# A change to a kernel

A Trainium2 kernel in raw Bass. Each change is traced through the code before it is run; then its result is given, and at the end why.

## The inputs

From the reference program:

~~~python
D_MODEL = 1024
BATCH = 1
SEQ = 256
DEPTH = 2
D_RNN = D_MODEL
N_LRU_BLOCKS = 8
LRU_BLOCK = D_RNN // N_LRU_BLOCKS
CONV_WIDTH = 4
CONV_PAD_LEFT = 1
LRU_C = 8.0
HEAD_DIM = 64
HEADS_PER_GROUP = 4
WINDOWS = (128, 512, 2048)
DILATIONS = (1, 4, 16)
N_GROUPS = len(WINDOWS)
N_ATT_HEADS = N_GROUPS * HEADS_PER_GROUP
ATT_WIDTH = N_ATT_HEADS * HEAD_DIM
ATT_OUT = HEADS_PER_GROUP * HEAD_DIM
ROT_DIM = HEAD_DIM // 4
ROPE_THETA = 500000.0
BAND_BLOCK = 64
N_BRANCHES = 2
IN_WIDTH = 2 * D_RNN + 3 * ATT_WIDTH + N_BRANCHES * D_MODEL
D_FF = 2816
N_EXPERTS = 8
TOP_K = 2
D_EXPERT = 3584
N_DENSE = (DEPTH + 1) // 2
N_MOE = DEPTH // 2
RMS_EPS = 1e-6
kernel_name = "hybrid_rglru_dilated_attn_moe_encoder"
_drawn_inputs = setup_inputs
def setup_inputs(seed: int = 0) -> dict:
    key = jax.random.key(seed)
    ks = jax.random.split(key, 24)
    f32 = jnp.float32
    def nrm(k, shape, fan_in):
        return jax.random.normal(k, shape, f32) * (fan_in ** -0.5)
    u = jax.random.uniform(ks[10], (DEPTH, 2, D_RNN), f32, 0.9, 0.999)
    a0 = u ** (1.0 / LRU_C)
    lru_lambda = jnp.log(a0) - jnp.log1p(-a0)
    return {
        "x": jax.random.normal(ks[0], (BATCH, SEQ, D_MODEL), f32),
        "norm_mix_g": 1.0 + 0.02 * jax.random.normal(ks[1], (DEPTH, D_MODEL), f32),
        "w_in": nrm(ks[2], (DEPTH, D_MODEL, IN_WIDTH), D_MODEL),
        "conv_w": nrm(ks[3], (DEPTH, CONV_WIDTH, D_RNN), CONV_WIDTH),
        "conv_b": 0.02 * jax.random.normal(ks[4], (DEPTH, D_RNN), f32),
        "w_rgate": nrm(ks[5], (DEPTH, 2, N_LRU_BLOCKS, LRU_BLOCK, LRU_BLOCK), LRU_BLOCK),
        "b_rgate": 0.02 * jax.random.normal(ks[6], (DEPTH, 2, D_RNN), f32),
        "w_igate": nrm(ks[7], (DEPTH, 2, N_LRU_BLOCKS, LRU_BLOCK, LRU_BLOCK), LRU_BLOCK),
        "b_igate": 0.02 * jax.random.normal(ks[8], (DEPTH, 2, D_RNN), f32),
        "lru_lambda": lru_lambda,
        "w_proj_lru": nrm(ks[11], (DEPTH, D_RNN, D_MODEL), D_RNN),
        "w_proj_att": nrm(ks[12], (DEPTH, ATT_OUT, D_MODEL), ATT_OUT),
        "w_out": nrm(ks[13], (DEPTH, D_MODEL, D_MODEL), D_MODEL),
        "norm_ffn_g": 1.0 + 0.02 * jax.random.normal(ks[14], (DEPTH, D_MODEL), f32),
        "w_dense_gate": nrm(ks[15], (N_DENSE, D_MODEL, D_FF), D_MODEL),
        "w_dense_up": nrm(ks[16], (N_DENSE, D_MODEL, D_FF), D_MODEL),
        "w_dense_down": nrm(ks[17], (N_DENSE, D_FF, D_MODEL), D_FF),
        "w_router": nrm(ks[18], (N_MOE, D_MODEL, N_EXPERTS), D_MODEL),
        "w_exp_gate": nrm(ks[19], (N_MOE, N_EXPERTS, D_MODEL, D_EXPERT), D_MODEL),
        "w_exp_up": nrm(ks[20], (N_MOE, N_EXPERTS, D_MODEL, D_EXPERT), D_MODEL),
        "w_exp_down": nrm(ks[21], (N_MOE, N_EXPERTS, D_EXPERT, D_MODEL), D_EXPERT),
        "final_norm_g": 1.0 + 0.02 * jax.random.normal(ks[22], (D_MODEL,), f32),
    }
def setup_inputs(seed=0):
    import zlib
    import numpy as np
    out = dict(_drawn_inputs(seed))
    spreads = {}
    factors = {'b_rgate': 3.326, 'b_igate': 2.945, 'final_norm_g': 2.824}
    for name, (base, spread) in spreads.items():
        noise = np.random.default_rng([zlib.crc32(name.encode()), seed]).standard_normal(out[name].shape)
        drawn = base * np.exp(spread * noise) if base else spread * noise
        out[name] = __import__('jax').numpy.asarray(drawn.astype(out[name].dtype))
    for name, factor in factors.items():
        out[name] = (out[name] * factor).astype(out[name].dtype)
    return out
~~~

## The kernel

This version passes the check below. Parts that the changes do not touch are left out, as marked.

~~~python
from collections import deque
from contextlib import ExitStack
import numpy as np
import concourse.bass as bass
from concourse import mybir
F32 = mybir.dt.float32
F32R = mybir.dt.float32r
I32 = mybir.dt.int32
ALU = mybir.AluOpType
ACT = mybir.ActivationFunctionType
AX = mybir.AxisListType
P = 128
D = 1024
KT = D // P
T = 256
TB = T // P
DEPTH = 2
CB = 512
HEADS, SLOTS, GROUPS, DH = 12, 4, 3, 64
QK = 2 * HEADS * DH
VW = HEADS * DH
WINDOWS, DILATIONS = (128, 512, 2048), (1, 4, 16)
UNITS = TB * SLOTS
PAIRS = UNITS // 2
KEYS = T + 2 * P
RES = 4
F_DENSE, F_EXP, EXPERTS = 2816, 3584, 8
EPS = 1e-6
SCALE = DH ** -0.5
NEG = -1e30
PART = 2048
HALF = PART // 2
R = 6
H = 4
LAG = 3
MIXER = ([(("x", n), "n", i) for i in range(2) for n in range(2)]
# ... lines 37 to 41 left out
DSTEPS = F_DENSE // CB
STRIP = 32
GROUPS_E = 3
CAP = STRIP * GROUPS_E
LANES = P // STRIP
UNITS_E = 2
LANE_W = F_EXP // (UNITS_E * LANES)
UNIT_W = LANES * LANE_W
UNIT_TILES = LANE_W // STRIP
UNIT_PARTS = 2 * KT
def dense_order():
    out = []
    for c in range(DSTEPS + 1):
        kind, parts = ("n", 2) if c < DSTEPS else ("h", 1)
        step = [((w, c), kind, i) for w in ("gate", "up") for i in range(parts)]
        out += sorted(step, key=lambda part: part[2]) if c == 0 else step
        if c:
            out += [(("down", c - 1, n), "n", 0) for n in range(2)]
    return out[:-1] + [(("down", DSTEPS, 0), "s", 0)] + out[-1:]
def expert_order():
    out = [("in", u, kt + k, m) for u in range(UNITS_E) for kt in range(0, KT, 2) for m in range(2) for k in range(2)]
    return out + [("down", d) for d in range(UNITS_E * UNIT_TILES // 2)]
E_ORDER = expert_order()
E_PARTS = len(E_ORDER)
N_IN = E_ORDER.index(("down", 0))
N_DOWN = E_PARTS - N_IN
AT_COMBINE = [2, 2, 4, 4]
WHOLE = N_DOWN // 4 * 4
HID_TURNS = TB * (P // STRIP) ** 2
PUT_OFF = 3
E_TURNS = 4
TURNED_G = GROUPS_E * (P // STRIP)
SLOW = 2
SETS = 4
ROW_ACT = 12
ROW_DVE = 5
BY_GROUP = (2, 0, 1)
def schedule():
    steps = []
    def norm_half(k, n):
        steps.extend([("xg", k, n), ("sq", k, n)])
# ... lines 83 to 87 left out
        def at(gap, *what):
            side.setdefault(gap, []).extend(what)
# ... lines 90 to 155 left out
            def turns(name, half):
                c = name[1] - 1
                if c < 0 or c == DSTEPS - 1 or name[0] == "down":
                    at_ = None
                else:
                    at_ = half + 4 * (name[0] == "up")
                out = [("tt", L, c, g) for g in {0: (0, 1), 1: (2,), 2: (3,), 3: (4, 5), 4: (6,), 5: (7,)}.get(at_, ())]
                return out + [("tc", L, c)] * (at_ == 5)
# ... lines 164 to 184 left out
STEPS = schedule()
# ... lines 186 to 218 left out
HALF_AT, LAST_HALF, PAIR, FREED, KIND, TURN, N_TURN, N_HALF, HIGHS = tables()
STATIC_PARTS = N_HALF // 2
assert E_PARTS % SLOW == 0 and LANE_W % STRIP == 0 and UNIT_W <= PART
WIDE = R + H
def wide_ring():
    loads = [(STATIC_PARTS + R - 1 - i) // R for i in range(R)] + [0] * (WIDE - R)
    place, value = [], []
    for m in range(EXPERTS * E_PARTS):
        p = (STATIC_PARTS + m) % R if m < R else m if m < WIDE else place[m - WIDE]
        loads[p] += 1
        place.append(p)
        value.append(16 * loads[p])
    return place, value, loads
PLACE, LANDED_AT, LOADS = wide_ring()
C_ID, C_IOTA, C_BEFORE, C_ONES = 0, P, 2 * P, 3 * P
C_MASK = 4 * P
C_COS = C_MASK + TB * KEYS
C_SIN = C_COS + TB * 8
C_LOW = C_SIN + TB * 8
C_END = C_LOW + EXPERTS * EXPERTS
V_CONVW = 0
V_CONVB = V_CONVW + DEPTH * 4 * KT
V_BR = V_CONVB + DEPTH * KT
V_BI = V_BR + DEPTH * 2 * KT
V_LAM = V_BI + DEPTH * 2 * KT
V_ROUTER = V_LAM + DEPTH * 2 * KT
V_END = V_ROUTER + KT * EXPERTS
def build(nc, stream, e_in, e_down, gates_w, x_in, norms, consts_in, vecs_in, out, tokens, table):
    with ExitStack() as ctx:
        def keep(name, shape, dt=F32, into=ctx):
            return into.enter_context(nc.sbuf_tensor(name, shape, dt))
        def sem(name):
            return ctx.enter_context(nc.semaphore(name))
# ... lines 252 to 262 left out
        xn = keep("xn", [P, TB, D])
        gain = keep("gain", [P, D])
        const = keep("const", [P, C_END])
        vec = keep("vec", [P, V_END])
        NC = DEPTH * 2 * KT
# ... lines 268 to 344 left out
        bank = [ctx.enter_context(nc.psum_tensor(f"bank{i}", [P, CB], F32)) for i in range(4)]
        mid = ctx.enter_context(nc.psum_tensor("mid", [P, 2, CB], F32))
        turn = [ctx.enter_context(nc.psum_tensor(f"turn{i}", [P, CB], F32)) for i in range(2)]
        sT = xn[:, :, :].rearrange("p b d -> p (b d)")[:, 0:4 * N_DOWN * STRIP].rearrange(
            "p (s d t) -> p s d t", s=4, d=N_DOWN)
        early = [bank[0][:, :], bank[1][:, :], bank[2][:, :]]
        late = [bank[3][:, :], mid[:, 0, :], mid[:, 1, :]]
        def acc(p, b):
            return mid[:, b, :] if p == 2 else bank[2 * p + b][:, :]
# ... lines 354 to 356 left out
        before = const[:, C_BEFORE:C_BEFORE + P]
# ... lines 358 to 368 left out
        ms, sd, rstd = (small[:, 2 * i:2 * i + 2] for i in range(3))
# ... lines 370 to 398 left out
        rstd_ready = sem("inverse_deviation_ready")
# ... lines 400 to 451 left out
        g_full = sem("gather_full")
        g_ready = sem("gathered")
# ... lines 454 to 457 left out
        summed = sem("output_added")
        row_act = sem("output_rows_scalar_steps")
        row_dve = sem("output_rows_vector_steps")
        row_blank = sem("output_rows_blank")
        row_stored = sem("output_rows_stored")
        pick_s = sem("pick_steps")
        pick_ready = sem("picks_ready")
        pick_landed = [sem(f"pick_landed{i}") for i in range(2 * TB)]
        picked_added = sem("picked_added")
        zeroed = sem("zeroed")
        out_sem = sem("out_landed")
        final_sum = sem("final_squares_summed")
        idle_s = sem("root_table_fetched")
        done = sem("final_ready")
        def product_done(eng, key):
            eng.wait_ge(used, LAST_HALF[key])
        def bank_full(eng, idx):
            eng.wait_ge(turned, idx + 1)
        def bank_read(eng, idx):
            eng.wait_ge(turn_free[idx % 2], idx // 2 + 1)
        def split_hi(act, h):
            part = h // 2
            if h == 0:
                act.wait_ge(first_landed, 16)
            elif h % 2 == 0 or h == 1:
                act.wait_ge(landed[part % R], 16 * (part // R + 1))
            if h >= H:
                act.wait_ge(used, h - H + 1)
            lo = (h % 2) * HALF
            n = CB if h == 0 else HALF
            nc.scalar.activation(w_hi[:, h % H, 0:n], raw[:, part % R, lo:lo + n],
                                 ACT.Copy).then_inc(hi_ready, 1)
        def split_lo(dve, h):
            part = h // 2
            lo = (h % 2) * HALF
            dve.wait_ge(hi_ready, h + 1)
            nc.vector.tensor_tensor(w_lo[:, h % H, :], raw[:, part % R, lo:lo + HALF],
                                    w_hi[:, h % H, :].bitcast(F32), ALU.subtract).then_inc(lo_ready, 1)
        def half_of(key, part):
            return HALF_AT[key, part]
        def scans_done(L, d, hf):
            return (L * 2 + d) * KT + 4 * (hf + 1)
        def evac_value(key, n=0):
            return FREED[key][n] + TB
        def evacuated(eng, key, n=0):
            eng.wait_ge(pair_free[PAIR[key][n]], evac_value(key, n))
        def mid_before(L, use):
            lru = min(use, 8)
            at_ = use - lru
            return L * (8 + PAIRS) + use, L * (8 * 4 + UNITS) + 4 * lru + 2 * at_
        def by_residue(a):
            return a.rearrange("p n (j r) -> p n r j", r=RES)
        def xslice(n):
            return slice(n * CB, (n + 1) * CB)
        gain_row, ones_row = qk[0:1, 0, 0:D], qk[0:1, 1, 0:P]
        def x_done(eng, k, n, b):
            L = (k - 1) // 2
            if k == 0:
                eng.wait_ge(s_x[n], 16)
                return
            if k % 2:
                key = (L, ("out", n))
            else:
                key = (L, ("down", DSTEPS, 0) if n == 0 else ("down", DSTEPS - 1, 1))
            eng.wait_ge(pair_free[PAIR[key][0]], FREED[key][0] + b + 1)
        U0 = N_HALF
        E_LAST = EXPERTS * E_PARTS
        ROUNDS = [0, EXPERTS, 2 * EXPERTS + 1]
        def each_expert(eng, pas):
            if pas == 0:
                for e in range(EXPERTS):
                    yield e
            else:
                with eng.Fori(0, EXPERTS) as e:
                    yield e
        FETCHES = [0, EXPERTS - 1, 2 * EXPERTS - 1]
        ENDS = ((0, 0, early[0]), (1, 0, early[1]), (0, 1, early[2]), (1, 1, late[0]))
        def column(e):
            return slice(e, e + 1) if type(e) is int else bass.ds(e, 1)
        def is_first(pas, e):
            return pas == 0 and type(e) is int and e == 0
        def is_last(pas, e):
            return pas == 0 and type(e) is int and e == EXPERTS - 1
        def outputs_from(pas):
            return (-EXPERTS, 1, EXPERTS + 2)[pas]
        def turns_from(pas):
            return E_TURNS * outputs_from(pas)
        def seven(pas, e):
            return pas == 0 and not is_last(pas, e)
        def gT_of(pas, e):
            return gTs[e % 2] if pas == 0 else gTs[0]
        def weights_of(pas, i, e):
            if pas:
                return raw[:, i % SLOW, :]
            if e or i >= R:
                return wide[:, PLACE[e * E_PARTS + i], :]
            return raw[:, PLACE[i], :]
        def set_of(n):
            n = n % SETS
            return (sums_a, sums_w)[n // (SETS // 2)][:, n % (SETS // 2), :, :]
        def part_landed(eng, pas, i, e):
            if pas == 0:
                m = e * E_PARTS + i
                eng.wait_ge(landed[PLACE[m]], LANDED_AT[m])
            else:
                p = i % SLOW
                eng.wait_ge(landed[p], 16 * (LOADS[p] + (pas - 1) * E_LAST // SLOW + i // SLOW + 1)
                            + e * (16 * E_PARTS // SLOW))
        def expert_part(i, e):
            if E_ORDER[i][0] == "in":
                return e_in[e * N_IN + i, :, :], UNIT_W
            return e_down[e * N_DOWN + (i - N_IN), :, :], PART
        block = ctx.enter_context(nc.Block())
        @block.sync
        def _(sp):
            def load(slot_, part):
                sp.dma_start(raw[:, slot_, :], stream[part, :, :]).then_inc(landed[slot_], 16)
            def load_x(n):
                sp.dma_start(x[:, :, xslice(n)], x_in.rearrange("(b p) d -> p b d", p=P)[:, :, xslice(n)]
                             ).then_inc(s_x[n], 16)
            load_x(0)
            sp.dma_start(raw[:, 0, 0:HALF], stream[0, :, 0:HALF]).then_inc(first_landed, 16)
            sp.dma_start(raw[:, 0, HALF:PART], stream[0, :, HALF:PART]).then_inc(landed[0], 16)
            load_x(1)
            for i in range(1, R):
                load(i, i)
            with sp.Fori(1, STATIC_PARTS // R) as j:
                for i in range(R):
                    sp.wait_ge(lo_ready, 2 * R * j + 2 * (i + 1) - 2 * R)
                    load(i, j * R + i)
            for part in range(STATIC_PARTS // R * R, STATIC_PARTS):
                sp.wait_ge(lo_ready, 2 * (part - R + 1))
                load(part % R, part)
            def load_expert(place, slot_, i, e):
                source, w = expert_part(i, e)
                sp.dma_start(place[:, slot_, 0:w], source).then_inc(landed[slot_], 16)
            for m in range(R):
                sp.wait_ge(lo_ready, 2 * (STATIC_PARTS + m - R + 1))
                load_expert(raw, PLACE[m], m, 0)
            def expert_loads(u0):
                with sp.Fori(0, EXPERTS - 1) as e:
                    for i in range(E_PARTS):
                        sp.wait_ge(used, u0 + i + 1 + e * E_PARTS)
                        if i + SLOW < E_PARTS:
                            load_expert(raw, i % SLOW, i + SLOW, e)
                        else:
                            load_expert(raw, i % SLOW, i + SLOW - E_PARTS, e + 1)
                for i in range(E_PARTS - SLOW):
                    sp.wait_ge(used, u0 + E_LAST - E_PARTS + i + 1)
                    load_expert(raw, i % SLOW, i + SLOW, EXPERTS - 1)
            for m in range(R, E_LAST):
                sp.wait_ge(used, U0 if m < WIDE else U0 + m - WIDE + 1)
                load_expert(wide, PLACE[m], m % E_PARTS, m // E_PARTS)
            sp.wait_ge(route_ready, 1)
            n = sp.value_load(most_i[0:1, 0:1], min_val=0, max_val=T)
            with sp.If(n > CAP):
                for pas in (1, 2):
                    for i in range(SLOW):
                        sp.wait_ge(used, U0 + pas * E_LAST)
                        load_expert(raw, i, i, 0)
                    expert_loads(U0 + pas * E_LAST)
            for b in range(TB):
                for n in range(2):
                    sp.wait_ge(done, 2 * b + n + 1)
                    sp.dma_start(out[b * P:(b + 1) * P, xslice(n)], xn[:, b, xslice(n)]).then_inc(out_sem, 16)
            sp.wait_ge(out_sem, 16 * 2 * TB)
        @block.gpsimd
        def _(pool):
            def load_gain(k):
                pool.dma_start(gain[:, :], norms[k:k + 1, :].to_broadcast([P, D])).then_inc(s_gain, 16)
            pool.wait_ge(landed[R - 1], 16)
            pool.dma_start(wg[:, :, :, :, :].rearrange("p a b n d -> p (a b n d)"),
                           gates_w[0, :, :]).then_inc(s_wg, 16)
            pool.dma_start(const[:, P:C_END], consts_in[:, P:C_END]).then_inc(s_const, 16)
            for s in STEPS:
                if s[0] == "xg" and s[2] == 1:
                    pool.wait_ge(xn_ready, 2 * TB * (s[1] + 1))
                    load_gain(s[1] + 1)
                elif s == ("evac", 0, ("out", 0)):
                    product_done(pool, (0, ("att", 0)))
                    pool.dma_start(wg[:, :, :, :, :].rearrange("p a b n d -> p (a b n d)"),
                                   gates_w[1, :, :]).then_inc(s_wg, 16)
            pool.wait_ge(ms_ready, 2 * DEPTH)
            nc.gpsimd.memset(slot[:, :, :], -1.0).then_inc(blank, 1)
            nc.gpsimd.memset(share[:, :, :], 0.0).then_inc(blank, 1)
            nc.gpsimd.memset(selT[:, :].bitcast(F32), 0.0).then_inc(selT_ready, 1)
            for n in range(2):
                nc.gpsimd.memset(spare[:, 2 * n:2 * n + 2, :], 0.0).then_inc(selT_ready, 1)
            pool.wait_ge(s_gain, 16 * 2 * DEPTH)
            pool.wait_ge(xs_ready, 2 * TB)
            pool.dma_start(tokens.rearrange("(b p) d -> p b d", p=P), xs[:, :, :]).then_inc(stored, 16)
            nc.gpsimd.memset(y_rows[:, :], 0.0).then_inc(row_blank, 1)
            pool.wait_ge(row_blank, 1)
            pool.dma_start(table[0:1, :], y_rows[0:1, :]).then_inc(row_stored, 16)
            pool.wait_ge(stored, 16)
            def fetch(n, e):
                pool.wait_ge(index_ready, n + 1 + e)
                nc.gpsimd.indirect_dma_start(fetched[0:CAP, :], None, tokens,
                                             bass.IndirectOffsetOnAxis(ap=index[0:CAP, 0:1], axis=0)).then_inc(rows_landed, 16)
            for e in range(EXPERTS - 1):
                if e:
                    pool.wait_ge(g_turned, TURNED_G * e)
                fetch(FETCHES[0], e)
                pool.wait_ge(row_dve, ROW_DVE * (e + 1))
                pool.dma_start(table[1 + e * CAP:1 + (e + 1) * CAP, :], y_rows[0:CAP, :]).then_inc(row_stored, 16)
            pool.wait_ge(row_stored, 16 * EXPERTS)
            pool.wait_ge(pick_ready, 2 * TB)
            for k in range(2):
                for b in range(TB):
                    nc.gpsimd.indirect_dma_start(picked[:, 2 * b + k, :], None, table,
                                                 bass.IndirectOffsetOnAxis(ap=pick_i[:, k, b:b + 1], axis=0)
                                                 ).then_inc(pick_landed[2 * b + k], 16)
            pool.wait_ge(route_ready, 1)
            n = pool.value_load(most_i[0:1, 0:1], min_val=0, max_val=T)
            with pool.If(n > CAP):
                pool.wait_ge(used, U0 + E_LAST)
                for blank_ in (y_hi, y_lo):
                    nc.gpsimd.memset(blank_[:, :].bitcast(F32), 0.0).then_inc(y_blank, 1)
                for pas in (1, 2):
                    for e in range(EXPERTS):
                        pool.wait_ge(g_turned, TURNED_G * (FETCHES[pas] + e))
                        fetch(FETCHES[pas], e)
        @block.scalar
        def _(act):
            act.dma_start(gain_row, norms[0:1, :]).then_inc(s_gain0, 16)
            act.dma_start(const[:, 0:P], consts_in[:, 0:P]).then_inc(s_id, 16)
            act.dma_start(vec[:, :], vecs_in).then_inc(s_vec, 16)
            hi = [0]
            def turn_high(dst, src, idx):
                bank_full(act, idx)
                nc.scalar.activation(dst, src, ACT.Copy).then_inc(turn_hi, 1)
                hi[0] += 1
            ahead = [0]
            def split_half():
                if ahead[0] < N_HALF:
                    split_hi(act, ahead[0])
                ahead[0] += 1
            def square(k, n, b, place, ready=sq_sum):
                if n == 0 and b == 0 and k:
                    act.wait_ge(ms_ready, k)
                nc.scalar.activation(place, x[:, b, xslice(n)], ACT.Square,
                                     accum_out=ss[:, n, b:b + 1]).then_inc(ready, 1)
            def deviation(k):
                act.wait_ge(ms_ready, k + 1)
                nc.scalar.activation(sd, ms, ACT.Sqrt).then_inc(sd_ready, 1)
            for s in STEPS:
# ... lines 704 to 730 left out
                elif kind == "evac":
# ... lines 732 to 737 left out
                    if what in ("x", "y", "qkv"):
                        product_done(act, key)
                        act.wait_ge(rstd_ready, 2 * L + 1)
                        if what == "y" and n == 0:
                            act.wait_ge(rope_done, 2 * (L + 1))
# ... lines 743 to 748 left out
                        nc.scalar.activation(dst, acc(p, 0)[:, 0:w], ACT.Copy,
                                             scale=rstd[:, 0:1]).then_inc(pair_free[p], 1)
                    elif what in ("g0", "g1"):
                        product_done(act, key)
# ... lines 753 to 757 left out
                        for b in range(TB):
                            dst = qk[:, b, xslice(n)] if what == "g1" else sg0[:, b, xslice(n)]
                            nc.scalar.activation(dst, acc(p, b), ACT.Copy,
                                                 scale=rstd[:, b:b + 1]).then_inc(pair_free[p], 1)
                    elif what == "gate":
                        product_done(act, key)
                        act.wait_ge(rstd_ready, 2)
                        w = CB if n < DSTEPS else 2 * P
                        if n >= 2:
# ... lines 767 to 813 left out
                elif kind == "le":
# ... lines 815 to 817 left out
                    for q in range(4):
                        n = 4 * hf + q
                        col = (L * 2 + d) * KT + n
                        nc.scalar.activation(rg[:, n, :], rg[:, n, :], ACT.Exp,
                                             scale=rate[:, 1, col:col + 1]).then_inc(decay_ready, 1)
                elif kind == "lb":
                    nc.scalar.activation(root[:, :, :], root[:, :, :], ACT.Sqrt).then_inc(sq_ready, 1)
                elif kind == "lf":
                    _, L, pr = s
                    act.wait_ge(lru_full, 4 * L + pr + 1)
                    nc.scalar.activation(lru_hi[:, 2 * pr:2 * pr + 2, :], gy[:, 2 * pr:2 * pr + 2, :],
                                         ACT.Copy).then_inc(lru_hi_ready, 1)
                elif kind == "tq":
                    idx = TURN[s]
                    bank_full(act, idx)
                    act.wait_ge(scanned, scans_done(s[1], 1, int(s[2] in (2, 3))))
                    nc.scalar.activation(qkT[:, s[2], :, :],
                                         turn[idx % 2][:, :].rearrange("p (a t) -> p a t", a=2),
                                         ACT.Copy).then_inc(turn_free[idx % 2], 1)
                elif kind == "am":
                    _, L, w = s
# ... lines 839 to 844 left out
                elif kind == "ap":
# ... lines 846 to 848 left out
                    for q in range(2):
                        idx = TURN[s] + q
                        bank_full(act, idx)
                        nc.scalar.activation(pt[q][:, :, :],
                                             turn[idx % 2][:, :].rearrange("p (a t) -> p a t", a=4),
                                             ACT.Copy).then_inc(turn_free[idx % 2], 1)
                elif kind == "av":
                    b, a = s[2] // 2, s[2] % 2
# ... lines 857 to 864 left out
                elif kind == "tc":
                    c = s[2]
                    act.wait_ge(hid_turned, HID_TURNS * (c + 1))
                    if c >= 2:
                        product_done(act, (0, ("down", c - 2, 1)))
                    nc.scalar.activation(hT_hi[c % 2][:, :, :], hidT[:, :, :], ACT.Copy).then_inc(turn_hi, 1)
                elif kind == "th":
                    c = s[2]
                    w = 4 if c < DSTEPS else 2
                    for b in range(TB):
# ... lines 875 to 877 left out
                        turn_high(hT_hi[c % 2][:, 0:w, b * P:(b + 1) * P],
                                  turn[idx % 2][:, 0:w * P].rearrange("p (k t) -> p k t", k=w), idx)
            act.wait_ge(rstd_ready, 2 * DEPTH)
            for n in range(2):
                for b in range(TB):
                    nc.scalar.activation(xs[:, b, xslice(n)], xn[:, b, xslice(n)], ACT.Copy,
                                         scale=rstd[:, b:b + 1]).then_inc(xs_ready, 1)
            act.wait_ge(top_ready, 1)
            nc.scalar.activation(lg[:, :, :], lg[:, :, :], ACT.Exp).then_inc(share_exp, 1)
            def experts(pas):
                u0 = U0 + pas * E_LAST
                y0 = outputs_from(pas)
                q0 = pas * EXPERTS * UNITS_E
                def gathered():
                    if pas:
                        act.wait_ge(g_turned, TURNED_G * FETCHES[pas])
                    for j in range(2):
                        act.wait_ge(g_full, 2 * pas + j + 1)
                        nc.scalar.activation(gTs[0][:, 4 * j:4 * j + 4, :],
                                             early[j][:, 0:4 * CAP].rearrange("p (k t) -> p k t", k=4),
                                             ACT.Copy).then_inc(g_ready, 1)
                def output(e):
                    act.wait_ge(y_blank, 2)
                    act.wait_ge(used, u0 + e * E_PARTS)
                    nc.scalar.activation(y_hi[0:CAP, xslice(0)], turn[0][0:CAP, :], ACT.Copy).then_inc(y_act, 1)
                    nc.scalar.activation(yt[0:2 * STRIP, :], turn[1][2 * STRIP:P, :], ACT.Copy).then_inc(y_act, 1)
                    nc.scalar.activation(yt[2 * STRIP:CAP, :], turn[0][CAP:P, :], ACT.Copy).then_inc(y_act, 1)
                    act.wait_ge(y_dve, 3 * y0 + 2 + e * 3)
                    act.wait_ge(y_act, 4 * y0 + 3 + e * 4)
                    nc.scalar.activation(y_hi[0:CAP, xslice(1)], yt[0:CAP, :], ACT.Copy).then_inc(y_act, 1)
                def output_rows(e):
                    def piece(dst, src):
                        nc.scalar.activation(dst, src, ACT.Copy).then_inc(row_act, 1)
                    act.wait_ge(used, u0 + e * E_PARTS)
                    act.wait_ge(selT_ready, 3)
                    piece(yt[64:96, :], late[2][0:32, :])
                    piece(high_0[0:32, :], late[2][64:96, :])
                    piece(high_0[64:96, :], late[2][96:128, :])
                    piece(high_1[64:96, :], late[2][32:64, :])
                    piece(high_1[0:32, :], turn[0][96:128, :])
                    piece(yt[0:64, :], turn[1][0:64, :])
                    piece(low_1[64:96, :], turn[1][96:128, :])
                    piece(high_0[32:64, :], turn[1][32:64, :])
                    piece(low_0[0:32, :], turn[1][64:96, :])
                    piece(low_0[32:64, :], turn[1][64:96, :])
                    act.wait_ge(row_dve, ROW_DVE * (e - 1) + 1)
                    piece(low_1[32:64, :], high_1[0:32, :])
                    piece(high_1[32:64, :], high_1[0:32, :])
                gathered()
                for e in each_expert(act, pas):
                    if is_last(pas, e):
                        act.wait_ge(route_ready, 1)
                        most_reg.append(act.value_load(most_i[0:1, 0:1], min_val=0, max_val=T))
                    if pas:
                        output(e)
                    elif e:
                        output_rows(e)
                    for u in range(UNITS_E):
                        act.wait_ge(used, u0 + (u + 1) * UNIT_PARTS - 2 + e * E_PARTS)
                        for n_, t_ in enumerate(BY_GROUP):
                            if not is_first(pas, e) or u:
                                act.wait_ge(hT_turned, GROUPS_E * (q0 + u - 1) + n_ + 1 + e * (GROUPS_E * UNITS_E))
                            nc.scalar.activation(eh[t_][:, :], early[t_][:, 0:LANE_W],
                                                 ACT.Silu).then_inc(e_silu, 1)
            def last_deviation(b):
                act.wait_ge(ms_ready, 2 * DEPTH + b + 1)
                nc.scalar.activation(sd[:, b:b + 1], ms[:, b:b + 1], ACT.Sqrt).then_inc(sd_ready, 1)
            def ends(pas, between=False):
                y0 = outputs_from(pas)
                nc.scalar.activation(idle, ident[:, 0:1], ACT.Sqrt).then_inc(idle_s, 1)
                if pas == 0:
                    act.wait_ge(rows_done, 1)
                else:
                    act.wait_ge(used, U0 + (pas + 1) * E_LAST)
                nc.scalar.activation(yt[2 * STRIP:CAP, :], turn[0][CAP:P, :], ACT.Copy).then_inc(y_act, 1)
                act.wait_ge(used, U0 + (pas + 1) * E_LAST)
                nc.scalar.activation(yt[0:2 * STRIP, :], turn[1][2 * STRIP:P, :], ACT.Copy).then_inc(y_act, 3)
                for i, (b, n, _) in enumerate(ENDS):
                    if between and i == 3:
                        last_deviation(0)
                    act.wait_ge(summed, 4 * (y0 + EXPERTS) + i + 1)
                    square(2 * DEPTH, n, b, xn[:, b, xslice(n)], final_sum)
            most_reg = []
            experts(0)
            with act.If(most_reg[0] > CAP):
                ends(0)
                for pas in (1, 2):
                    experts(pas)
                    ends(pas)
                last_deviation(0)
                last_deviation(1)
            with act.Else():
                ends(0, between=True)
                last_deviation(1)
        @block.tensor
        def _(pe):
            def turn_bank(idx):
                if idx >= 2:
                    pe.wait_ge(turn_free[idx % 2], idx // 2)
                return turn[idx % 2]
            def gemm(key, part, hh, s_hi, s_lo, highs=0, banks=(), low=0):
                kind = KIND[key]
                kts, cols, width = {"n": (2, CB, 1), "h": (4, 2 * P, 1), "w": (1, CB, 2), "s": (2, CB, 2)}[kind]
                last_kt = (1 if (key, 1) not in HALF_AT else 2) * 2 * kts - 1
# ... lines 982 to 1019 left out
            def stay_busy(times):
                key = (DEPTH - 1, ("out", 0))
                evacuated(pe, key)
                for _ in range(times):
                    nc.tensor.matmul(acc(PAIR[key][0], 1)[:, 0:2 * P], ident, const[:, 0:2 * P],
                                     start=True, stop=True)
# ... lines 1026 to 1199 left out
                             stop=True).then_inc(rank_full, 1)
            nc.tensor.matmul(late[0][:, 0:EXPERTS], ones, mask[:, 0, :], start=True, stop=False)
            nc.tensor.matmul(late[0][:, 0:EXPERTS], ones, mask[:, 1, :], start=False,
                             stop=True).then_inc(count_full, 1)
            stay_busy(1)
            def gather(j):
                for k in range(4):
                    kt = 4 * j + k
                    for b in range(TB):
                        ins = nc.tensor.matmul(early[j][:, k * CAP:(k + 1) * CAP], xs[:, b, kt * P:(kt + 1) * P],
                                               sel[:, b, :], start=b == 0, stop=b == TB - 1)
                ins.then_inc(g_full, 1)
            def combine(i):
                b, n = i // 2, i % 2
                rows = selT[:, b * P:(b + 1) * P]
                nc.tensor.matmul(turn[i % 2][:, :], rows, y_hi[:, xslice(n)], start=True, stop=False)
                nc.tensor.matmul(turn[i % 2][:, :], rows, y_lo[:, xslice(n)], start=False,
                                 stop=True).then_inc(e_turned, 1)
            def strip(s_):
                return slice(STRIP * s_, STRIP * (s_ + 1))
            def experts(pas):
                c0, y0 = ROUNDS[pas], outputs_from(pas)
                q0 = pas * EXPERTS * UNITS_E
                def outputs_ready(e):
                    pe.wait_ge(y_act, 4 * (y0 + 1) + e * 4)
                    pe.wait_ge(y_dve, 3 * (y0 + 1) + e * 3)
                pe.wait_ge(sel_ready, TB * (c0 + 1))
                if pas:
                    pe.wait_ge(summed, 4 * y0)
                for j in range(2):
                    pe.wait_ge(xs_ready, TB * (j + 1))
                    gather(j)
                pe.wait_ge(route_ready, 1)
                for e in each_expert(pe, pas):
# ... lines 1234 to 1236 left out
                    for i, (what, *which) in enumerate(E_ORDER):
                        for m, at_ in enumerate(AT_COMBINE):
                            if i == at_ and pas:
                                if m == 0:
                                    outputs_ready(e)
                                    pe.wait_ge(selT_ready, pas * EXPERTS + 3 + e)
                                if m >= 2:
                                    pe.wait_ge(summed, 4 * y0 + m - 1 + e * 4)
                                combine(m)
                        part_landed(pe, pas, i, e)
                        w_ = weights_of(pas, i, e)
                        if what == "in":
                            u, kt, m = which
                            if i == 0:
                                pe.wait_ge(g_ready, 2 * (pas + 1))
                                if not is_first(pas, e):
                                    pe.wait_ge(g_turned, TURNED_G * FETCHES[pas] + e * TURNED_G)
                            if kt == 0 and not (is_first(pas, e) and u == 0):
                                pe.wait_ge((e_silu, e_hid)[m], GROUPS_E * (q0 + u) + e * (GROUPS_E * UNITS_E))
                            if kt == 0 and u == 0 and m == 1 and pas == 0 and e:
                                pe.wait_ge(row_act, ROW_ACT * (e - 1) + 4)
                            for t_ in range(GROUPS_E):
                                for r in range(LANES):
                                    ins = nc.tensor.matmul((early, late)[m][t_][strip(r), 0:LANE_W], gT[:, kt, strip(t_)],
                                                           w_[:, r * LANE_W:(r + 1) * LANE_W],
                                                           start=kt == 0, stop=kt == KT - 1)
                        else:
                            if i == N_IN and pas:
                                pe.wait_ge(summed, 4 * y0 + 4 + e * 4)
                            elif i == N_IN and e:
                                pe.wait_ge(row_act, ROW_ACT * e)
# ... lines 1268 to 1285 left out
                                def term(bank_, lane, h_, b_, from_=0, to=N_DOWN - 1):
                                    return nc.tensor.matmul(bank_[strip(lane), :], h_, b_, start=d == from_, stop=d == to)
# ... lines 1288 to 1349 left out
        def _(dve):
            links = [0]
            hi = [0]
            def link(ins):
                ins.then_inc(chain, 1)
                links[0] += 1
                dve.wait_ge(chain, links[0])
            def turn_low(dst, dst_hi, src, idx):
                hi[0] += 1
                dve.wait_ge(turn_hi, hi[0])
                nc.vector.tensor_tensor(dst, src, dst_hi.bitcast(F32),
                                        ALU.subtract).then_inc(turn_free[idx % 2], 1)
            def inverse_deviation(k):
                if k < 2 * DEPTH:
                    dve.wait_ge(sq_sum, 4 * (k + 1))
                link(nc.vector.tensor_tensor(ms, ss[:, 0, :], ss[:, 1, :], ALU.add))
                nc.vector.tensor_scalar(ms, ms, 1.0 / D, EPS, ALU.mult, ALU.add).then_inc(ms_ready, 1)
                dve.wait_ge(sd_ready, k + 1)
                nc.vector.reciprocal(rstd, sd).then_inc(rstd_ready, 1)
                dve.wait_ge(rstd_ready, k + 1)
            def rates(stage):
                r0, r1, r2 = rate[:, 0, :], rate[:, 1, :], rate[:, 2, :]
                TERMS = 9
# ... lines 1373 to 1398 left out
            def split_half():
                if ahead[0] < N_HALF:
                    split_lo(dve, ahead[0])
                ahead[0] += 1
            last_sum = {}
            nc.vector.memset(ones_row, 1.0).then_inc(ones_ready, 1)
            for s in STEPS:
# ... lines 1406 to 1553 left out
                elif kind == "rope":
                    _, L, i = s
                    z = qk[:, :, :].rearrange("p b (h w) -> p b h w", w=DH)
                    NH = QK // DH
# ... lines 1558 to 1561 left out
                    W = TB * NH * 8
# ... lines 1563 to 1719 left out
            def select(col):
                for b in range(TB):
                    nc.vector.tensor_scalar(sel[:, b, :], iota[:, 0:CAP], slot[:, b, col], None,
                                            ALU.is_equal).then_inc(sel_ready, 1)
# ... lines 1724 to 1737 left out
            def add_output(n, b, half, place, col):
                dve.wait_ge(e_turned, n)
                xs_ = x[:, b, xslice(half)]
                nc.vector.scalar_tensor_tensor(out=xs_, in0=place, scalar=share[:, b, col],
                                               in1=xs_, op0=ALU.mult, op1=ALU.add).then_inc(summed, 1)
            def experts(pas):
# ... lines 1744 to 1746 left out
                def output(e):
                    dve.wait_ge(y_act, 4 * y0 + 1 + e * 4)
                    nc.vector.tensor_tensor(y_lo[0:CAP, xslice(0)], turn[0][0:CAP, :],
                                            y_hi[0:CAP, xslice(0)].bitcast(F32), ALU.subtract).then_inc(y_dve, 1)
                    dve.wait_ge(y_act, 4 * y0 + 2 + e * 4)
                    half = yt[0:2 * STRIP, :]
                    nc.vector.tensor_tensor(half, turn[1][0:2 * STRIP, :], half, ALU.add).then_inc(y_dve, 1)
                    dve.wait_ge(y_act, 4 * y0 + 4 + e * 4)
                    nc.vector.tensor_tensor(y_lo[0:CAP, xslice(1)], yt[0:CAP, :],
                                            y_hi[0:CAP, xslice(1)].bitcast(F32), ALU.subtract).then_inc(y_dve, 1)
                def step(ins, n):
                    ins.then_inc(pick_s, 1)
                    dve.wait_ge(pick_s, n)
# ... lines 1760 to 1783 left out
                def add_picked():
                    for k in range(2):
                        for b in range(TB):
                            dve.wait_ge(pick_landed[2 * b + k], 16)
                            if k:
                                dve.wait_ge(picked_added, b + 1)
                            nc.vector.scalar_tensor_tensor(
                                out=x[:, b, :], in0=picked[:, 2 * b + k, :], scalar=pick[:, 2 + k, b:b + 1],
                                in1=x[:, b, :], op0=ALU.mult, op1=ALU.add).then_inc(picked_added, 1)
                c0 = ROUNDS[pas]
                def turn_fetched(e):
                    dve.wait_ge(rows_landed, 16 * (FETCHES[pas] + 1) + e * 16)
                    gT = gT_of(pas, e + 1)
                    for t_ in range(GROUPS_E):
                        own_ = fetched[STRIP * t_:STRIP * (t_ + 1), :].rearrange("p (k f) -> p k f", f=P)
                        for z in range(P // STRIP):
                            lanes = slice(STRIP * z, STRIP * (z + 1))
                            nc.vector.transpose(gT[lanes, :, STRIP * t_:STRIP * (t_ + 1)],
                                                own_[:, :, lanes]).then_inc(g_turned, 1)
# ... lines 1803 to 1816 left out
                    def last_sum_of(d):
                        n = e * N_DOWN + d
                        own_ = set_of(n)
                        w_ = weights_of(pas, N_IN + d, e)
                        dve.wait_ge(w_second, n + 1)
                        nc.vector.tensor_tensor(own_[:, 3, :], w_[:, 2 * CB:3 * CB], own_[:, 2, :],
                                                ALU.subtract).then_inc(w_sums, 1)
# ... lines 1824 to 1839 left out
                def turn_selection(n, e):
                    dve.wait_ge(sel_ready, TB * n + e * TB)
                    for j in range(GROUPS_E):
                        for r in range(P // STRIP):
                            lanes = slice(STRIP * r, STRIP * (r + 1))
                            nc.vector.transpose(
                                rows[STRIP * j:STRIP * (j + 1), :].rearrange("p (b t) -> p b t", b=TB)[:, :, lanes],
                                sel[lanes, :, STRIP * j:STRIP * (j + 1)]).then_inc(rows_turned, 1)
# ... lines 1848 to 1852 left out
                for e in each_expert(dve, pas):
# ... lines 1854 to 1900 left out
                    for u in range(UNITS_E):
# ... lines 1902 to 1906 left out
                        for n_, t_ in enumerate(BY_GROUP):
                            dve.wait_ge(e_silu, done_ + n_ + 1 + e * step_e)
                            nc.vector.tensor_tensor(eh[t_][:, :], late[t_][:, 0:LANE_W], eh[t_][:, :],
                                                    ALU.mult).then_inc(e_hid, 1)
                        for n_, t_ in enumerate(BY_GROUP):
                            dve.wait_ge(e_hid, done_ + n_ + 1 + e * step_e)
                            nc.vector.transpose(
                                hT[:, u * UNIT_TILES:(u + 1) * UNIT_TILES, STRIP * t_:STRIP * (t_ + 1)],
# ... lines 1915 to 1926 left out
            def ends(pas):
                y0, te = outputs_from(pas), turns_from(pas) + EXPERTS * E_TURNS
                last = slice(EXPERTS, EXPERTS + 1)
                dve.wait_ge(picked_added, 2 * TB)
                if pas == 0:
                    dve.wait_ge(rows_done, 1)
                else:
                    dve.wait_ge(used, U0 + (pas + 1) * E_LAST)
                nc.vector.tensor_copy(y_end[0:CAP, :], turn[0][0:CAP, :]).then_inc(y_dve, 1)
                dve.wait_ge(used, U0 + (pas + 1) * E_LAST)
                dve.wait_ge(y_act, 4 * (y0 + EXPERTS) + 4)
                half = yt[0:2 * STRIP, :]
                nc.vector.tensor_tensor(half, turn[1][0:2 * STRIP, :], half, ALU.add).then_inc(y_dve, 2)
                for i in range(4):
                    add_output(te + i + 1, *ENDS[i], last)
                if pas:
                    dve.wait_ge(final_sum, 4 * (pas + 1))
            def last_norm():
                dve.wait_ge(s_gain, 16 * 2 * DEPTH)
                def mean(b):
                    one = slice(b, b + 1)
                    dve.wait_ge(final_sum, TB + 1 + b)
                    link(nc.vector.tensor_tensor(ms[:, one], ss[:, 0, one], ss[:, 1, one], ALU.add))
                    nc.vector.tensor_scalar(ms[:, one], ms[:, one], 1.0 / D, EPS, ALU.mult, ALU.add).then_inc(ms_ready, 1)
                def inverse(b):
                    one = slice(b, b + 1)
                    dve.wait_ge(sd_ready, 2 * DEPTH + b + 1)
                    nc.vector.reciprocal(rstd[:, one], sd[:, one]).then_inc(rstd_ready, 1)
                    dve.wait_ge(rstd_ready, 2 * DEPTH + b + 1)
                def scaled(b, n):
                    nc.vector.scalar_tensor_tensor(
                        out=xn[:, b, xslice(n)], in0=x[:, b, xslice(n)], scalar=rstd[:, b:b + 1],
                        in1=gain[:, xslice(n)], op0=ALU.mult, op1=ALU.mult).then_inc(done, 1)
                mean(0)
                inverse(0)
                scaled(0, 0)
                mean(1)
                scaled(0, 1)
                inverse(1)
                scaled(1, 0)
                scaled(1, 1)
            most_reg = []
            experts(0)
            linked = links[0]
            with dve.If(most_reg[0] > CAP):
                ends(0)
                for pas in (1, 2):
                    nc.vector.tensor_scalar(slot[:, :, :], slot[:, :, :], -float(CAP), None,
                                            ALU.add).then_inc(zeroed, 1)
                    dve.wait_ge(zeroed, pas)
# ... lines 1977 to 1983 left out
def pack_cols(w, kt, cols):
    return w.reshape(kt, P, cols).transpose(1, 0, 2)
def part_of(w, kind, i):
    if kind == "s":
        return pack_cols(w, 2, D).reshape(P, 2, 2, CB).transpose(0, 2, 1, 3).reshape(P, PART)
    kt = {"n": 4, "h": 8, "w": 2}[kind]
    return pack_cols(w[i * kt * P:(i + 1) * kt * P], kt, w.shape[1]).reshape(P, PART)
# ... lines 1991 to 1993 left out
    def put(*part):
        nonlocal n
        out[n] = part_of(*part)
        n += 1
# ... lines 1998 to 2031 left out
def expert_weights(inp):
    both = np.stack([inp["w_exp_gate"][0], inp["w_exp_up"][0]], axis=1)
    both = both.reshape(EXPERTS, 2, KT // 2, 2, P, UNITS_E, UNIT_W).transpose(0, 5, 2, 1, 3, 4, 6)
    down = inp["w_exp_down"][0].reshape(EXPERTS, UNITS_E, LANES, UNIT_TILES, STRIP, D).transpose(0, 1, 3, 2, 4, 5)
    down = down.reshape(EXPERTS, N_DOWN, 2, P, D).transpose(0, 1, 3, 2, 4)
    return (np.ascontiguousarray(both).reshape(EXPERTS * N_IN, P, UNIT_W),
            np.ascontiguousarray(down).reshape(EXPERTS * N_DOWN, P, PART))
def token_order():
    return np.arange(T).reshape(T // RES, RES).transpose().reshape(T)
# ... lines 2041 to 2063 left out
def by_channel(a):
    a = a.reshape(a.shape[:-1] + (a.shape[-1] // P, P))
    return np.moveaxis(a, -1, 0).reshape(P, -1)
def kernel(**inputs):
# ... lines 2068 to 2084 left out
    aps = [nc.dram_tensor(f"in_{k}", a.shape, mybir.dt.from_np(a.dtype), kind="ExternalInput").ap()
           for k, a in arrays.items()]
    out = nc.dram_tensor("out_x", (T, D), F32, kind="ExternalOutput").ap()
    tokens = nc.dram_tensor("tokens", (T, D), F32, kind="Internal").ap()
    table = nc.dram_tensor("table", (1 + (EXPERTS - 1) * CAP, D), F32, kind="Internal").ap()
# ... lines 2090 to 2093 left out
~~~

## The check

Each version is built for the chip and then run in the instruction-level simulator with its race detector on. The run must end, and the outputs must be finite and agree with the reference within bounds. A version can fail by a data race, a semaphore race, a deadlock, NaN or inf, wrong values, a read of memory that it has not written, or a refusal by the build. The simulator fills memory that was never written with NaN and refuses most reads of bytes that still belong to an earlier tile.

## Change 1, to the kernel above

~~~diff
--- before.py
+++ after.py
@@ -466,6 +466,8 @@
         picked_added = sem("picked_added")
         zeroed = sem("zeroed")
         out_sem = sem("out_landed")
+        gained = sem("last_block_times_gain")
+        last_done = sem("last_quarter_ready")
         final_sum = sem("final_squares_summed")
         idle_s = sem("root_table_fetched")
         done = sem("final_ready")
@@ -616,10 +618,9 @@
                         sp.wait_ge(used, U0 + pas * E_LAST)
                         load_expert(raw, i, i, 0)
                     expert_loads(U0 + pas * E_LAST)
-            for b in range(TB):
-                for n in range(2):
-                    sp.wait_ge(done, 2 * b + n + 1)
-                    sp.dma_start(out[b * P:(b + 1) * P, xslice(n)], xn[:, b, xslice(n)]).then_inc(out_sem, 16)
+            for i, (b, n) in enumerate(((0, 0), (0, 1), (1, 0))):
+                sp.wait_ge(done, i + 1)
+                sp.dma_start(out[b * P:(b + 1) * P, xslice(n)], xn[:, b, xslice(n)]).then_inc(out_sem, 16)
             sp.wait_ge(out_sem, 16 * 2 * TB)
         @block.gpsimd
         def _(pool):
@@ -669,6 +670,11 @@
                                                  ).then_inc(pick_landed[2 * b + k], 16)
             pool.wait_ge(route_ready, 1)
             n = pool.value_load(most_i[0:1, 0:1], min_val=0, max_val=T)
+            def times_gain(pas):
+                for n_ in range(2):
+                    pool.wait_ge(summed, 4 * (outputs_from(pas) + EXPERTS) + 2 * n_ + 2)
+                    nc.gpsimd.tensor_tensor(picked[:, 0, xslice(n_)], x[:, 1, xslice(n_)], gain[:, xslice(n_)],
+                                            ALU.mult).then_inc(gained, 1)
             with pool.If(n > CAP):
                 pool.wait_ge(used, U0 + E_LAST)
                 for blank_ in (y_hi, y_lo):
@@ -677,6 +683,9 @@
                     for e in range(EXPERTS):
                         pool.wait_ge(g_turned, TURNED_G * (FETCHES[pas] + e))
                         fetch(FETCHES[pas], e)
+                times_gain(2)
+            with pool.Else():
+                times_gain(0)
         @block.scalar
         def _(act):
             act.dma_start(gain_row, norms[0:1, :]).then_inc(s_gain0, 16)
@@ -894,7 +903,7 @@
                     for j in range(2):
                         act.wait_ge(g_full, 2 * pas + j + 1)
                         nc.scalar.activation(gTs[0][:, 4 * j:4 * j + 4, :],
-                                             early[j][:, 0:4 * CAP].rearrange("p (k t) -> p k t", k=4),
+                                             late[1 + j][:, 0:4 * CAP].rearrange("p (k t) -> p k t", k=4),
                                              ACT.Copy).then_inc(g_ready, 1)
                 def output(e):
                     act.wait_ge(y_blank, 2)
@@ -942,6 +951,13 @@
             def last_deviation(b):
                 act.wait_ge(ms_ready, 2 * DEPTH + b + 1)
                 nc.scalar.activation(sd[:, b:b + 1], ms[:, b:b + 1], ACT.Sqrt).then_inc(sd_ready, 1)
+            def last_quarter():
+                act.wait_ge(gained, 2)
+                act.wait_ge(rstd_ready, 2 * DEPTH + 2)
+                nc.scalar.activation(xn[:, 1, xslice(1)], picked[:, 0, xslice(1)], ACT.Copy,
+                                     scale=rstd[:, 1:2]).then_inc(last_done, 1)
+                act.wait_ge(last_done, 1)
+                act.dma_start(out[P:2 * P, xslice(1)], xn[:, 1, xslice(1)]).then_inc(out_sem, 16)
             def ends(pas, between=False):
                 y0 = outputs_from(pas)
                 nc.scalar.activation(idle, ident[:, 0:1], ACT.Sqrt).then_inc(idle_s, 1)
@@ -966,9 +982,11 @@
                     ends(pas)
                 last_deviation(0)
                 last_deviation(1)
+                last_quarter()
             with act.Else():
                 ends(0, between=True)
                 last_deviation(1)
+                last_quarter()
         @block.tensor
         def _(pe):
             def turn_bank(idx):
@@ -1206,7 +1224,7 @@
                 for k in range(4):
                     kt = 4 * j + k
                     for b in range(TB):
-                        ins = nc.tensor.matmul(early[j][:, k * CAP:(k + 1) * CAP], xs[:, b, kt * P:(kt + 1) * P],
+                        ins = nc.tensor.matmul(late[1 + j][:, k * CAP:(k + 1) * CAP], xs[:, b, kt * P:(kt + 1) * P],
                                                sel[:, b, :], start=b == 0, stop=b == TB - 1)
                 ins.then_inc(g_full, 1)
             def combine(i):
@@ -1247,8 +1265,9 @@
                         w_ = weights_of(pas, i, e)
                         if what == "in":
                             u, kt, m = which
+                            if (u, m) == (0, 0) and kt in (0, 4):
+                                pe.wait_ge(g_ready, 2 * pas + 1 + kt // 4)
                             if i == 0:
-                                pe.wait_ge(g_ready, 2 * (pas + 1))
                                 if not is_first(pas, e):
                                     pe.wait_ge(g_turned, TURNED_G * FETCHES[pas] + e * TURNED_G)
                             if kt == 0 and not (is_first(pas, e) and u == 0):
@@ -1963,8 +1982,9 @@
                 mean(1)
                 scaled(0, 1)
                 inverse(1)
-                scaled(1, 0)
-                scaled(1, 1)
+                dve.wait_ge(gained, 1)
+                nc.vector.tensor_scalar(xn[:, 1, xslice(0)], picked[:, 0, xslice(0)], rstd[:, 1:2], None,
+                                        ALU.mult).then_inc(done, 1)
             most_reg = []
             experts(0)
             linked = links[0]
~~~

### Trace

1. The hunks in diff order.
 - Two new semaphores, `gained` and `last_done`.
 - SP: the output loop now stores three quarters on `done` 1, 2, 3; the final `out_sem` wait of 64 stays.
 - GpSimd: `times_gain(pas)` writes `picked[:, 0, ...]` from `x[:, 1, ...]` and `gain`, after `summed`, incrementing `gained`; it is called in the `If` and in a new `Else`.
 - ScalarE `gathered()`: source moves from `early[j]` to `late[1 + j]`.
 - ScalarE `last_quarter()`: scales `picked[:, 0, 512:1024]` into `xn[:, 1, 512:1024]`, then a DMA to `out`; called in both branches.
 - TensorE `gather(j)`: destination moves to `late[1 + j]`.
 - TensorE expert loop: the `g_ready` wait splits from one at `i == 0` into waits at kt 0 and kt 4 of u 0, m 0.
 - VectorE `last_norm`: `scaled(1, 0)` becomes a `tensor_scalar` from `picked` after `gained` 1; `scaled(1, 1)` goes away.

2. Output counts. `done` is raised by `scaled(0, 0)`, `scaled(0, 1)` and the new `tensor_scalar`: 3, matching `sp.wait_ge(done, i + 1)` for i = 0..2, in the order (0,0), (0,1), (1,0). `out_sem` gets 3·16 from SP and 16 from ScalarE, so `sp.wait_ge(out_sem, 16 * 2 * TB)` = 64 is met only by all four. The count closes.

3. `times_gain(0)`: `outputs_from(0)` = -8, so the waits are `summed` 2 and 4. `ENDS` runs (0,0), (1,0), (0,1), (1,1): the second add completes `x[:, 1, 0:512]` and the fourth `x[:, 1, 512:1024]`. Each read follows its write. For pas 2 the waits are 4·18 + 2 = 74 and 76, the same base as `4 * (y0 + EXPERTS) + i + 1` on ScalarE.

4. Could the write of `picked[:, 0, :]` meet an earlier reader or the landing DMA? `add_picked` waits `pick_landed` and raises `picked_added`; `ends` on VectorE waits `picked_added` 2·TB = 4 before its `add_output`. `summed` therefore carries the order to GpSimd. `gain` is settled by `pool.wait_ge(s_gain, 16 * 2 * DEPTH)` earlier on the same queue. All three operands are SBUF, which GpSimd may access; the Trainium skill's PSUM page bars it only from PSUM.

5. `last_quarter`: `rstd_ready` reaches 4 from the four `inverse_deviation` calls and 6 from the two `inverse` calls, so 2·DEPTH + 2 = 6 means `rstd[:, 1:2]` is written. `gained` 2 covers the second half of `picked`. On the `Else` path the earlier ScalarE square into `xn[:, 1, 512:1024]` raised `final_sum`, which `mean(1)` waits at 4 before `rstd_ready` 6, so that write is complete; on the `If` path VectorE's `ends(2)` waits `final_sum` 12 before that. The DMA waits `last_done` 1. The VectorE quarter waits `gained` 1 and its own `rstd_ready` 6 inside `inverse(1)`. This tail is ordered, and no cycle appears: GpSimd waits only on `summed`, which needs neither `gained` nor `done`.

6. Banks of the moved gather. `late = [bank[3], mid[:, 0, :], mid[:, 1, :]]`, so gather 0 goes to mid bank 0 and gather 1 to mid bank 1; 4·CAP = 384 fp32 columns fit the 512 of a bank. `stay_busy` writes on TensorE itself. The earlier readers of `mid` lie partly in left-out lines, so nothing is claimed about them. The rank and count matmuls' consumers are also partly left out.

7. The expert order, by hand. `expert_order()` gives for u = 0: i=0 (kt 0, m 0), i=1 (kt 1, m 0), i=2 (kt 0, m 1), i=3 (kt 1, m 1), i=4 (kt 2, m 0), i=5 (kt 3, m 0), i=6 and 7 (kt 2, 3, m 1), i=8 (kt 4, m 0). The new wait `if (u, m) == (0, 0) and kt in (0, 4)` fires at i=0 with value 2·0 + 1 + 0 = 1, and at i=8 with value 2. As to data, kt 0..3 read `gT[:, 0:4, :]`, written by the first copy; kt 4..7 need the second, and i=8 waits for it. The read side of `gT` closes.

8. The write side: `(early, late)[m][t_]` with m = 1. At i=2, `t_` runs 0, 1, 2 over `late[0]`, `late[1]`, `late[2]`, with `start` true since kt is 0. So i=2 overwrites both banks that hold the gather. Has ScalarE read them by then? Its copies are `late[1]` → `gTs[0][:, 0:4, :]`, raising `g_ready` to 1, and `late[2]` → `gTs[0][:, 4:8, :]`, raising it to 2. At i=2 TensorE has waited only `g_ready` 1, so `late[1]` is safe and `late[2]` is the open question.

9. Every printed wait between i=0 and i=2 for pas 0, e = 0:
 - `kt == 0 and not (is_first(pas, e) and u == 0)` is false for the first expert, so no `e_silu`/`e_hid` wait.
 - `kt == 0 and u == 0 and m == 1 and pas == 0 and e` is false, as e = 0.
 - the combine waits need `pas` nonzero.
 - `part_landed(pe, 0, 2, 0)` waits a load of part m = 2 < R = 6, which SP issues after `lo_ready` of the static parts; it does not involve the second copy.
 - `route_ready` 1 precedes the loop; its increment is in left-out lines. No printed line makes it wait on `g_ready`, and the only printed `g_ready` waits are TensorE's own.
 - lines 1234-1236 are left out. They stand ahead of the part loop and are unchanged; the old text carried the gather wait at `i == 0`.
 Nothing printed orders ScalarE's second copy before i=2.

10. Could engine order supply it? `g_ready` 1 is raised by the first activation; the second starts afterwards on the same queue, and only after `g_full` 2, so it is certainly not covered by that value. TensorE meanwhile runs 24 matmuls for i=0 and 1, then writes `late[0]`, `late[1]`, `late[2]`. A timing margin may let the copy finish first, but a margin is no edge. The Trainium skill's PSUM page says two engines on one bank and quadrant at once raise a collision, and asks for semaphore guarding by bank; here bank `mid[:, 1, :]` has a ScalarE read and a TensorE write unguarded.

11. Before the change the gather lay in `early[0]` and `early[1]`, first overwritten at i=0, directly after `pe.wait_ge(g_ready, 2 * (pas + 1))`. The move buys two matmul groups for `late`, while the second wait was placed by the reader kt 4 and not by the overwriting i=2. In pas 1 and 2 the same gap exists: i=0 waits 2·pas + 1, and i=2's `e_silu`/`e_hid` waits concern earlier units.

12. Weighing. The output tail closes in counts and order. The one fault is the unordered pair: ScalarE's read of `late[2]` for `gTs[0][:, 4:8, :]` against the TensorE write at i=2, on the path every run takes. If timing went badly, wrong values would also follow, but the missing edge comes first. The forecast is a data race reported on `mid` at the first expert; the remaining doubt is an edge hidden in the increment of `route_ready` or lines 1234-1236.

Verdict before the run: it fails with a data race (chance of passing: 7 in 100).

### Result

The version failed with a data race.

~~~text
PsumBankConflict: PSUM bank conflict (core 0): PE WRITE(mid) and the earlier Activation READ(mid) both use PSUM bank 5, partitions 0-31, and nothing orders them: the earlier instruction is Activation instruction #524 and engine PE is only synchronized with Activation instructions through #523.
Prior Instruction I-3329 : ACT Activation wait:S[gather_full]>=2 out=[dt.float32@gT0_set+384:[[768, 128], [1, 384]]] in=[dt.float32@mid_set+512:[[1024, 128], [1, 384]], 0, 1, 0] func=ActivationFunctionType.Copy  update:S[gathered]++1
Current Instruction I-8098 :  PE Matmult out=[dt.float32@mid_set+512:[[1024, 32], [1, 448]]] in=[dt.float32@raw_set+2048:[[12288, 128], [1, 448]], dt.float32@gT0_set+64:[[768, 128], [1, 32]]] start_tensor_calc=True stop_tensor_calc=False tile_size=(128, 32) tile_position=(0, 0) 
~~~

## Trying a fix

Steps 8 to 11 found it: ScalarE #524, the `gather_full` >= 2 copy, reads `mid` at +512 (bank 5), which PE I-8098 overwrites at i=2, ordered only through #523. Count 2 must be awaited at i=2, the first overwrite; the same line serves all passes.

~~~diff
--- before.py
+++ after.py
@@ -1266,6 +1266,6 @@
                         if what == "in":
                             u, kt, m = which
-                            if (u, m) == (0, 0) and kt in (0, 4):
-                                pe.wait_ge(g_ready, 2 * pas + 1 + kt // 4)
+                            if (u, kt) == (0, 0):
+                                pe.wait_ge(g_ready, 2 * pas + 1 + m)
                             if i == 0:
                                 if not is_first(pas, e):
~~~

The wait now asks for 2·pas + 1 at i=0 and 2·pas + 2 at i=2, before any write to `late`. Queue order carries the second count to i=8, where kt 4 first reads the second half of `gT`. Both gathers precede the loop, so no cycle arises. The output tail closes on paper but has likely not been reached by the run; its GpSimd step and left-out users of `picked` are the remaining risk. Chance of passing: 86 in 100.

The patched version passed the check.

The pass confirms that the edge cures the fault. It adds no more order than i = 2 of pas 0 needs and gives up no part of the change; the version was not run on a chip. "the same line serves all passes" holds, but in pas 1 and 2 `outputs_ready(e)` orders i = 2 already. "before any write to `late`" is true of the part loop only: `gather(j)` writes there earlier. No run tested the output tail alone.

## Why change 1 failed

The rule, from the PSUM page: engines sharing a bank and quadrant need semaphore ordering. Before the change, `g_ready` 2 at i = 0 preceded the first overwrite. On a chip an overlap would raise a collision, but i = 0 and 1 put 24 matmuls of 448 columns before the first write to `late[2]`, and the two groups of i = 2 that write `late[0]` and `late[1]` put 8 more: about 6.0 µs serially at one warm column per cycle, or 1.5 µs if four tiles overlap, against about 0.5 µs for the copy. Harm is possible and not shown.

The trace in hindsight. The forecast before the first run was right. Step 9, with the order counted in steps 7 and 8, decided it. Step 11 is false in "In pas 1 and 2 the same gap exists": at i = 2 `outputs_ready(e)` runs first. In pas 1 it waits `y_act` 4·(1 + 1) = 8; `ends(0)` leaves 4, and `output(0)` supplies the other 4 behind `gathered()` on ScalarE's strict FIFO queue. In pas 2 it waits 44 over a base of 40. So the gap is in pas 0 only. The message settles step 12's doubt about `route_ready` and lines 1234-1236: no edge hid there. The patched version settles, for the path it ran, step 6's doubt about earlier readers of `mid` and the output tail of steps 2 to 5.

To carry over. When a staging result moves to PSUM banks that a later group of the loop overwrites, place each wait by the first overwriting matmul in issue order, not only by the first reader of the copied data; then recheck each pass separately, since other waits may order some of them.
